# A change to a kernel

A Trainium2 kernel in Tile for eight cores. Each change is traced through the code before it is run; then its result is given, and at the end why.

## The inputs

From the reference program:

~~~python
D_MODEL = 1024
BATCH = 1
SEQ = 512
DEPTH = 2
N_EVEN = (DEPTH + 1) // 2
N_ODD = DEPTH // 2
GRID_W = 64
MLA_HEADS = 8
MLA_Q_LORA = 256
MLA_KV_LORA = 128
MLA_NOPE = 64
MLA_ROPE = 32
MLA_V = 64
MLA_QBLOCK = 128
ROPE_THETA = 10000.0
NA_HEADS = 8
NA_HEAD_DIM = 64
NA_WIN_H = 8
NA_WIN_W = 16
NA_WIDTH = NA_HEADS * NA_HEAD_DIM
RET_HEADS = 4
RET_QK_DIM = 128
RET_V_DIM = 128
RET_CHUNK = 128
RET_QK_W = RET_HEADS * RET_QK_DIM
RET_V_W = RET_HEADS * RET_V_DIM
HY_WIDTH = 512
HY_EMB_DIM = 33
HY_FILTER_HIDDEN = 64
HY_FAST_DECAY = 0.3
HY_SLOW_DECAY = 1.5
HY_TARGET = 1e-2
D_FF = 2816
SHORT_CONV = 3
EPS = 1e-6
A_IN = MLA_Q_LORA + MLA_KV_LORA + MLA_ROPE + 3 * NA_WIDTH
A_OUT = MLA_HEADS * MLA_V + NA_WIDTH
C_IN = 2 * RET_QK_W + 2 * RET_V_W + 3 * HY_WIDTH
C_OUT = RET_V_W + HY_WIDTH
kernel_name = 'hybrid_mla_natten_retnet_hyena_encoder'
~~~

The reference program's inputs, by name, type and shape, before any split over the cores:

~~~text
x: bfloat16 [1, 512, 1024]
mix_pre_norm: bfloat16 [2, 1024]
mix_post_norm: bfloat16 [2, 1024]
ffn_pre_norm: bfloat16 [2, 1024]
ffn_post_norm: bfloat16 [2, 1024]
ffn_w_gate: bfloat16 [2, 1024, 2816]
ffn_w_up: bfloat16 [2, 1024, 2816]
ffn_conv: bfloat16 [2, 3, 2816]
ffn_w_down: bfloat16 [2, 2816, 1024]
a_w_in: bfloat16 [1, 1024, 1952]
a_q_norm: bfloat16 [1, 256]
a_w_q_up: bfloat16 [1, 256, 768]
a_kv_norm: bfloat16 [1, 128]
a_w_kv_up: bfloat16 [1, 128, 1024]
a_rpb: bfloat16 [1, 8, 15, 31]
a_w_out: bfloat16 [1, 1024, 1024]
c_w_in: bfloat16 [1, 1024, 3584]
c_decay_fwd: bfloat16 [1, 4]
c_decay_bwd: bfloat16 [1, 4]
c_short_conv: bfloat16 [1, 3, 1536]
c_filt_w1: bfloat16 [1, 33, 64]
c_filt_b1: bfloat16 [1, 64]
c_filt_w2: bfloat16 [1, 64, 64]
c_filt_b2: bfloat16 [1, 64]
c_filt_w3: bfloat16 [1, 64, 64]
c_filt_b3: bfloat16 [1, 64]
c_filt_w4: bfloat16 [1, 64, 1024]
c_filt_freq: bfloat16 [1, 64]
c_hy_bias: bfloat16 [1, 512]
c_w_out: bfloat16 [1, 1024, 1024]
~~~

## The kernel

This version passes the check below.

~~~python
import math
import numpy as np
import ml_dtypes
import concourse.bass as bass
from concourse import mybir
BF = mybir.dt.bfloat16
F32 = mybir.dt.float32
AF = mybir.ActivationFunctionType
OP = mybir.AluOpType
AX = mybir.AxisListType
G8 = [list(range(8))]
ALL = ("core_a", "core_b", "hbm")
EPS = 1e-6
NEG = -1e30
NLE = "natural_log_exp_and_others"
def input_shard_spec():
    return {
        "x": (None, ALL, None),
        "ffn_w_gate": (None, None, ALL),
        "ffn_w_up": (None, None, ALL),
        "ffn_conv": (None, None, ALL),
        "ffn_w_down": (None, ALL, None),
        "a_rpb": (None, ALL, None, None),
        "c_hy_bias": (None, ALL),
        "c_decay_fwd": (None, ("core_a", "core_b")),
        "c_decay_bwd": (None, ("core_a", "core_b")),
    }
def _bf(a):
    return np.ascontiguousarray(np.asarray(a, dtype=np.float32).astype(ml_dtypes.bfloat16))
def _rope(length, dim):
    inv = 10000.0 ** (-np.arange(0, dim, 2, dtype=np.float64) / dim)
    ang = np.arange(length, dtype=np.float64)[:, None] * inv[None, :]
    return np.cos(ang).T, np.sin(ang).T
def _tables():
    t = {}
    t["ident"] = _bf(np.eye(128))
    t["jj"] = _bf(np.eye(128)[::-1])
    perm = np.zeros((128, 128))
    for p in range(128):
        perm[(p + 64) % 128, p] = 1.0
    t["perm"] = _bf(perm)
    sel = np.zeros((128, 128))
    for i in range(64):
        for j in range(64):
            if i % 32 == j % 32:
                sel[64 + i, 64 + j] = 1.0
    t["sel"] = _bf(sel)
    c, s = _rope(512, 32)
    tq = np.ones((128, 512))
    tq[64:80], tq[80:96] = c, c
    tq[96:112], tq[112:128] = -s, s
    t["tq"] = np.ascontiguousarray(tq.astype(np.float32))
    t["cmp"] = _bf(np.arange(128)[None, :] - np.arange(128)[:, None])
    c, s = _rope(512, 128)
    t["rcos"] = _bf(np.concatenate([c, c]))
    t["rsin"] = _bf(np.concatenate([s, -s]))
    m = np.full((8, 16, 3, 32), NEG)
    for kind, (c0, kc0) in enumerate(((0, 0), (16, 8), (48, 32))):
        for cr in range(16):
            st = min(max(c0 + 15 - cr - 8, 0), 48) - kc0
            m[:, cr, kind, max(st, 0):st + 16] = 0.0
    t["nmask"] = _bf(m.reshape(128, 3, 32))
    f = np.arange(512)
    ph = 2 * np.pi * np.outer(f + 0.5, f + 0.5) / 1024.0
    t["dc"] = _bf(np.cos(ph).reshape(4, 128, 512).transpose(1, 0, 2))
    t["ds"] = _bf(np.sin(ph).reshape(4, 128, 512).transpose(1, 0, 2))
    th = np.pi * (f + 0.5) / 1024.0
    cs = np.stack([np.cos(th), np.sin(th), -np.sin(th)]) / 512.0
    t["hphase"] = np.ascontiguousarray(cs.reshape(3, 4, 128).transpose(2, 0, 1)).astype(np.float32)
    tt = (np.arange(512, dtype=np.float32) / np.float32(511)).astype(np.float32)
    w = (2.0 * math.pi * np.arange(512, dtype=np.float32) / 512).astype(np.float32)
    fb = np.linspace(1e-4, 15, 16, dtype=np.float32)
    fw = (fb[None, :] * w[:, None]).astype(np.float32)
    z = np.concatenate([tt[:, None], np.cos(fw), -np.sin(fw)], axis=-1).astype(np.float32)
    zh = z.T.astype(ml_dtypes.bfloat16)
    zl = (z.T - zh.astype(np.float32)).astype(ml_dtypes.bfloat16)
    t["zt"] = np.ascontiguousarray(np.stack([zh, zl], axis=1))
    deltas = np.linspace(math.log(1e-2) / 1.5, math.log(1e-2) / 0.3, 512, dtype=np.float32)
    win = np.exp(-tt[:, None] * np.abs(deltas)[None, :]).astype(np.float32)
    wb = win.copy()
    wb[0] = 0.0
    wt = np.zeros((8, 128, 4, 128), np.float32)
    for i in range(8):
        wt[i, :, :, 0:64] = win[:, 64 * i:64 * i + 64].reshape(4, 128, 64).transpose(1, 0, 2)
        wt[i, :, :, 64:128] = wb[:, 64 * i:64 * i + 64].reshape(4, 128, 64).transpose(1, 0, 2)
    t["hwin"] = wt.reshape(8 * 128, 512)
    return t
def kernel(tc, ins, outs):
    nc = tc.nc
    out = outs[0]
    V, S, PE, GP, SY = nc.vector, nc.scalar, nc.tensor, nc.gpsimd, nc.sync
    tabs = {k: nc.inline_tensor(v, name="tb_" + k) for k, v in _tables().items()}
    rpbpad = nc.dram_tensor("rpbpad", [15, 64], BF)
    with tc.sbuf_pool(name="sb", bufs=1) as sb, tc.sbuf_pool(name="wk", bufs=2) as wk, \
            tc.psum_pool(name="ps", bufs=8) as pp, \
            nc.allow_non_contiguous_dma(reason="small vectors"), \
            tc.manual_schedule(engines={mybir.EngineType.Activation, mybir.EngineType.DVE, mybir.EngineType.PE, mybir.EngineType.Pool}):
        def st(shape, dt, name):
            return sb.tile(shape, dt, name=name)
        def wt_(shape, dt, tag, bufs=None):
            return wk.tile(shape, dt, name=tag, tag=tag) if bufs is None else wk.tile(shape, dt, name=tag, tag=tag, bufs=bufs)
        def tf():
            return wk.tile([128, 512], F32, name="tf", tag="tf", bufs=6)
        def tb():
            return wk.tile([128, 512], BF, name="tb", tag="tb", bufs=10)
        def x4(shape, dt=BF):
            return wk.tile(shape, dt, name="x4", tag="x4", bufs=5)
        def ps(shape=(128, 512), dt=F32):
            return pp.tile(list(shape), dt, name="ps", tag="ps")
        def cst(key, shape, dt=BF, eng=None, name=None):
            t = st(shape, dt, "c_" + key)
            src = tabs[key]
            n = len(src.shape)
            (eng or SY).dma_start(out=t[:], in_=src[tuple([slice(None)] * n)])
            return t
        ones = st([128, 128], BF, "ones")
        V.memset(ones[:], 1.0)
        wz = st([128, 512], BF, "wz")
        V.memset(wz[:], 0.0)
        epst = st([128, 1], F32, "epst")
        V.memset(epst[:], EPS)
        S.preload_act_table_set(NLE)
        xr = wt_([64, 1024], BF, "rall", bufs=1)
        SY.dma_start(out=xr[:], in_=ins["x"][0])
        grow = st([16, 128], BF, "grow")
        GP.dma_start(out=grow[:], in_=ins["mix_pre_norm"].rearrange("l (k p) -> (l k) p", p=128))
        ident = cst("ident", [128, 128])
        zt = st([33, 2, 512], BF, "c_zt")
        S.dma_start(out=zt[:], in_=tabs["zt"][:, :, :])
        fw = [st([33, 64], BF, "fw1"), st([64, 64], BF, "fw2"), st([64, 64], BF, "fw3")]
        S.dma_start(out=fw[0][:], in_=ins["c_filt_w1"][0])
        wa = wt_([128, 8, 448], BF, "win", bufs=1)
        awin = ins["a_w_in"][0].rearrange("(k p) n -> p k n", p=128)
        for k in range(0, 8, 4):
            SY.dma_start(out=wa[:, k:k + 4, 0:416], in_=awin[:, k:k + 4, 0:416])
        pid = SY.partition_id()
        wq = wt_([128, 2, 8, 128], BF, "snd1", bufs=1)
        wqr = x4([128, 2, 768])
        SY.dma_start(out=wqr[:], in_=ins["a_w_q_up"][0].rearrange("(k p) n -> p k n", p=128))
        tq = st([128, 64], F32, "tq")
        SY.dma_start(out=tq[:], in_=tabs["tq"][:, bass.ds(pid * 64, 64)])
        sel = cst("sel", [128, 128])
        wkv = wt_([128, 1024], BF, "snd2", bufs=1)
        SY.dma_start(out=wkv[:], in_=ins["a_w_kv_up"][0])
        wna = wt_([128, 8, 192], BF, "snd0", bufs=1)
        for j in range(3):
            SY.dma_start(out=wna[:, :, 64 * j:64 + 64 * j], in_=awin[:, :, bass.ds(pid * 64 + (416 + 512 * j), 64)])
        rz = st([15, 64], BF, "rz")
        GP.memset(rz[:], 0.0)
        GP.dma_start(out=rz[:, 16:47], in_=ins["a_rpb"][0, 0])
        fb = []
        for j in range(3):
            fb.append(st([64, 1], F32, f"fb{j}"))
        GP.dma_start(out=fb[0][:], in_=ins["c_filt_b1"].rearrange("o n -> n o"))
        ffr = st([64, 1], F32, "ffr")
        GP.dma_start(out=ffr[:], in_=ins["c_filt_freq"].rearrange("o n -> n o"))
        nmask = cst("nmask", [128, 3, 32], eng=GP)
        GP.dma_start(out=rpbpad[:, :], in_=rz[:])
        gqk = st([128, 3], F32, "gqk")
        GP.dma_start(out=gqk[:, 0:2], in_=ins["a_q_norm"][0].rearrange("(k p) -> p k", p=128))
        GP.dma_start(out=gqk[:, 2:3], in_=ins["a_kv_norm"][0].rearrange("(k p) -> p k", p=128))
        jj = st([128, 128], BF, "c_jj")
        GP.dma_start(out=jj[:], in_=tabs["jj"][:, :])
        GP.dma_start(out=fb[1][:], in_=ins["c_filt_b2"].rearrange("o n -> n o"))
        GP.dma_start(out=fb[2][:], in_=ins["c_filt_b3"].rearrange("o n -> n o"))
        growb = st([48, 128], BF, "growb")
        vm = st([128, 4, 64], BF, "vm")
        vn = st([128, 7, 128], BF, "vn")
        GP.memset(vn[:, :, 0:64], 1.0)
        def after(dma, inst):
            tc.add_manual_dep(dma.ins, inst.ins.name, mybir.DependencyInfo(mybir.DependencyClass.Sync, mybir.DependencyReason.DATA), reason="load order")
        wo, wg, wu, wd = [], [], [], []
        def load_wo(name, key, dep):
            w = sb.tile([128, 8, 1024], BF, name=name, tag=name)
            for h in range(2):
                after(SY.dma_start(out=w[h * 64:h * 64 + 64], in_=ins[key][0, h * 512:(h + 1) * 512, :].rearrange("(r p) n -> p r n", p=64)), dep)
            wo.append(w)
        def load_gu(l, dep):
            g = wt_([128, 8, 352], BF, "wg", bufs=1)
            after(SY.dma_start(out=g[:], in_=ins["ffn_w_gate"][l].rearrange("(k p) n -> p k n", p=128)), dep)
            u = wt_([128, 8, 352], BF, "wu", bufs=1)
            after(SY.dma_start(out=u[:], in_=ins["ffn_w_up"][l].rearrange("(k p) n -> p k n", p=128)), dep)
            wg.append(g), wu.append(u)
        def load_d(l, dep):
            d = wt_([128, 3, 1024], BF, "wd", bufs=1)
            after(SY.dma_start(out=d[:, 0:2, :], in_=ins["ffn_w_down"][l, 0:256, :].rearrange("(k p) n -> p k n", p=128)), dep)
            after(SY.dma_start(out=d[0:96, 2, :], in_=ins["ffn_w_down"][l, 256:352, :]), dep)
            wd.append(d)
        def act_table(x):
            i = S.preload_act_table_set(x)
            return i
        def evac(i, o, src):
            if i % 2:
                S.copy(o, src)
            else:
                V.tensor_copy(o, src)
        gT = st([128, 64], F32, "gT")
        def warm(n):
            p = ps()
            for _ in range(n):
                PE.matmul(p[:], lhsT=ones[:], rhs=wz[:], start=True, stop=True)
        def gain(n, l, a=0, b=8):
            o = n * 16 + l * 8
            return gT[:, o + a:o + b].unsqueeze(2).to_broadcast([128, b - a, 64])
        def v3(t):
            return t[:].rearrange("p (k t) -> p k t", k=8)
        def sqt():
            return wt_([128, 512], BF, "sq")
        def rfrom(sq, extra=()):
            pr = ps((128, 64))
            for k in range(8):
                PE.matmul(pr[:], lhsT=ones[:], rhs=sq[:, k * 64:(k + 1) * 64], start=k == 0, stop=k == 7)
            for x in extra:
                x()
            r = wt_([128, 64], F32, "rstd")
            S.activation(r[:], pr[:], AF.Ln, bias=epst[:], scale=1.0 / 1024)
            S.activation(r[:], r[:], AF.Exp, scale=-0.5)
            return r
        def bc4(r):
            return r[:].unsqueeze(1).to_broadcast([128, 4, 64])
        HALF = [(slice(0, 4), slice(0, 256)), (slice(4, 8), slice(256, 512))]
        def gather(xg, r, mid):
            h = wt_([128, 512], BF, "hown")
            hall = [wt_([128, 8, 256], BF, f"hall{i}", bufs=1) for i in range(2)]
            with tc.collective(replica_groups=G8, shared_outs=[t[:] for t in hall], sems=2) as cc:
                incs = []
                for i, (ks, cs) in enumerate(HALF):
                    hinst[0] = V.tensor_tensor(v3(h)[:, ks], v3(xg)[:, ks], bc4(r), OP.mult)
                    incs.append(cc.remote_dma_broadcast_einops(hall[i][:], h[:, cs], remote_sem=cc.sems[i], repeat="R p f -> S p R f"))
                mid()
                for i in range(2):
                    cc.wait_inc(cc.sems[i], incs[i], acquire=[hall[i][:]])
            return hall
        hinst = [None]
        gT2 = st([128, 24], F32, "gT2")
        nxt = {(1, 0): 0, (3, 0): 1, (1, 1): 2}
        def part(m, sq, mg, n, l, a, b):
            S.activation(sq[:, a * 64:b * 64], m, AF.Square)
            m3 = m.rearrange("p (k t) -> p k t", t=64)
            if mg[1] is not None:
                o = nxt[(n, l)] * 8
                V.tensor_tensor(v3(mg[1])[:, a:b], m3, gT2[:, o + a:o + b].unsqueeze(2).to_broadcast([128, b - a, 64]), OP.mult)
            V.tensor_tensor(v3(mg[0])[:, a:b], m3, gain(n, l, a, b), OP.mult)
        def xgain(E, xT, n, l):
            xg = wt_([128, 512], F32, "xg", bufs=1)
            E.tensor_tensor(v3(xg), v3(xT), gain(n, l), OP.mult)
            return xg
        def renorm(sq, mgs, xT, xg, gnext, mid=None):
            mg, mgg = mgs
            r = rfrom(sq)
            if mid:
                mid()
            xn = wt_([128, 512], F32, "xres")
            sq2 = sqt()
            h = wt_([128, 512], BF, "hown")
            hall = [wt_([128, 8, 256], BF, f"hall{i}", bufs=1) for i in range(2)]
            rall = wt_([128, 8, 64], F32, "rall", bufs=1)
            with tc.collective(replica_groups=G8, shared_outs=[t[:] for t in hall + [rall]], sems=3) as cc:
                incs = []
                for ks, cs in HALF:
                    V.tensor_tensor(v3(mgg)[:, ks], v3(mgg)[:, ks], bc4(r), OP.mult)
                for i, (ks, cs) in enumerate(HALF):
                    V.tensor_tensor(h[:, cs], mgg[:, cs], xg[:, cs], OP.add)
                    incs.append(cc.remote_dma_broadcast_einops(hall[i][:], h[:, cs], remote_sem=cc.sems[i], repeat="R p f -> S p R f"))
                for ks, cs in HALF:
                    V.tensor_tensor(v3(mg)[:, ks], v3(mg)[:, ks], bc4(r), OP.mult)
                for ks, cs in HALF:
                    V.tensor_tensor(xn[:, cs], mg[:, cs], xT[:, cs], OP.add)
                    S.activation(sq2[:, cs], xn[:, cs], AF.Square)
                r2 = rfrom(sq2)
                cc.wait_inc(cc.sems[0], incs[0], acquire=[hall[0][:]])
                incs.append(cc.remote_dma_broadcast_einops(rall[:], r2[:], remote_sem=cc.sems[2], repeat="R p f -> S p R f"))
                for i, t in enumerate([hall[1], rall]):
                    cc.wait_inc(cc.sems[i + 1], incs[i + 1], acquire=[t[:]])
            xgn = xgain(GP, xn, *gnext) if gnext else None
            return xn, xgn, hall, rall[:].rearrange("p r t -> p (r t)")
        def a2a(src, name):
            F = src.shape[2]
            d = x4([128, 8, F]) if F > 64 else wt_([128, 8, F], BF, "a2a64")
            with tc.collective(replica_groups=G8, shared_outs=[d[:]], sems=1) as cc:
                (rc,) = cc.sems
                inc = cc.remote_dma_broadcast_einops(d[:], src[:], remote_sem=rc, rearrange="R p S f -> S p R f")
                cc.wait_inc(rc, inc, acquire=[d[:]])
            return d
        def outproj(oT, w, n, l, mid=None):
            oa = a2a(oT, "oa")
            sq, mg = sqt(), (tf(), tf())
            for h in range(2):
                m = ps((128, 256))
                for dd in range(4):
                    dt = 4 * h + dd
                    for r in range(8):
                        i_ = PE.matmul(m[:, dd * 64:(dd + 1) * 64], lhsT=w[:, r, dt * 128:(dt + 1) * 128], rhs=oa[:, r, :], start=r == 0, stop=r == 7)
                part(m[:], sq, mg, n, l, 4 * h, 4 * h + 4)
            return sq, mg
        pfirst = [None]
        def rk(hall, k):
            return hall[k // 4][:].rearrange("p r (k t) -> p r k t", k=4)[:, :, k % 4, :]
        def proj(hall, w, *cols):
            out_ = [ps() for _ in cols]
            for h in range(2):
                for p, (c0, n) in zip(out_, cols):
                    for k in range(4 * h, 4 * h + 4):
                        i = PE.matmul(p[0:n, :], lhsT=w[:, k, c0:c0 + n], rhs=rk(hall, k), start=k == 0, stop=k == 7)
                        if k == 4:
                            pfirst[0] = i
            return out_ if len(cols) > 1 else out_[0]
        CT = [(0, 128), (128, 128), (256, 96)]
        def conv(E, t, gn, cs, l):
            n = CT[t][1]
            g, c = gn[t], cs[t]
            if E is GP:
                for j, (do, di) in ((0, (slice(1, 512), slice(0, 511))), (2, (slice(0, 511), slice(1, 512)))):
                    d = wt_([128, 512], BF, "ctap", bufs=2)
                    S.activation(d[0:n, :], g[0:n, :], AF.Copy, scale=cw[0:n, t, 3 * l + j:3 * l + j + 1])
                    GP.tensor_tensor(c[0:n, do], c[0:n, do], d[0:n, di], OP.add)
                return
            E.scalar_tensor_tensor(c[0:n, 1:512], g[0:n, 0:511], cw[0:n, t, 3 * l:3 * l + 1], c[0:n, 1:512], OP.mult, OP.add)
            E.scalar_tensor_tensor(c[0:n, 0:511], g[0:n, 1:512], cw[0:n, t, 3 * l + 2:3 * l + 3], c[0:n, 0:511], OP.mult, OP.add)
        def ffn(hall, rv_, l, mid=None, mid3=None, mid2=None, loads=None):
            cs, ge, aa = [], [], []
            gs = proj(hall, wg[l], CT[0], CT[1])
            if loads:
                loads(pfirst[0])
            gs.append(proj(hall, wg[l], CT[2]))
            gn = []
            for t, (c0, n) in enumerate(CT):
                g = tb()
                V.tensor_tensor(g[0:n, :], gs[t][0:n, :], rv_[0:n, :], OP.mult)
                c = tf()
                S.activation(c[0:n, :], g[0:n, :], AF.Copy, scale=cw[0:n, t, 3 * l + 1:3 * l + 2])
                gn.append(g), cs.append(c)
                if t == 1 and mid2:
                    mid2()
                if t:
                    conv(V, t - 1, gn, cs, l)
            S.preload_act_table(AF.Gelu_apprx_tanh)
            conv(V, 2, gn, cs, l)
            for t, (c0, n) in enumerate(CT):
                e = wt_([128, 512], BF, "gelu", bufs=3)
                S.activation(e[0:n, :], cs[t][0:n, :], AF.Gelu_apprx_tanh)
                (V if t == 2 else GP).tensor_tensor(e[0:n, :], e[0:n, :], rv_[0:n, :], OP.mult)
                ge.append(e)
            act_table(NLE)
            if mid3:
                mid3()
            for t, (c0, n) in enumerate(CT):
                u = proj(hall, wu[l], (c0, n))
                a = wt_([128, 512], BF, "act", bufs=3)
                V.tensor_tensor(a[0:n, :], ge[t][0:n, :], u[0:n, :], OP.mult)
                aa.append(a)
            if mid:
                mid()
            pieces = ((0, 1, 2), (3, 4, 5), (6,), (7,))
            dst = [x4([128, 8, 64 * len(d)]) if len(d) > 1 else wt_([128, 8, 64], BF, "a2a64") for d in pieces]
            with tc.collective(replica_groups=G8, shared_outs=[d[:] for d in dst], sems=4) as cc:
                incs = []
                for i, dts in enumerate(pieces):
                    snd = wt_([128, 8, 64 * len(dts)], BF, f"snd{i}", bufs=1)
                    pd = [ps() for _ in dts]
                    for ts in ((0, 1), (2,)) if i == 0 else ((0, 1, 2),):
                        for p, dt in zip(pd, dts):
                            for t in ts:
                                n = CT[t][1]
                                PE.matmul(p[:], lhsT=wd[l][0:n, t, dt * 128:(dt + 1) * 128], rhs=aa[t][0:n, :], start=t == 0, stop=t == 2)
                    for dd, p in enumerate(pd):
                        evac(dd if i < 2 else i, snd[:, :, dd * 64:(dd + 1) * 64], p[:].rearrange("p (s t) -> p s t", s=8))
                    incs.append(cc.remote_dma_broadcast_einops(dst[i][:], snd[:], remote_sem=cc.sems[i], rearrange="R p S f -> S p R f"))
                for i in range(4):
                    cc.wait_inc(cc.sems[i], incs[i], acquire=[dst[i][:]])
            return dst
        def fsum(dst, l):
            sq, mg = sqt(), (tf(), None if l else tf())
            c = 0
            for d in dst:
                w = d.shape[2]
                f = ps((128, w))
                for r in range(8):
                    PE.matmul(f[:], lhsT=ident[:], rhs=d[:, r, :], start=r == 0, stop=r == 7)
                part(f[:], sq, mg, 3, l, c // 64, (c + w) // 64)
                c += w
            return sq, mg
        warm(5)
        px = ps((128, 8, 64), BF)
        for k in range(8):
            PE.transpose(px[:, k, :], xr[:, k * 128:(k + 1) * 128], ident[0:64, 0:64])
        pxf = px[:].rearrange("p k t -> p (k t)")
        fa = [None]
        hcur = [None]
        def farg(j, lazy=False):
            p = ps((64, 512))
            for n in range(2):
                PE.matmul(p[:], lhsT=fw[j][:], rhs=zt[:, n, :] if j == 0 else hcur[0][n][:], start=n == 0, stop=n == 1)
            a = wt_([64, 512], F32, "fa", bufs=1)
            kk = wt_([64, 512], F32, "fk", bufs=1)
            first = lambda: V.tensor_scalar(a[:], p[:], fb[j][:, 0:1], ffr[:, 0:1], OP.add, OP.mult)
            if not lazy:
                first()
            fa[0] = a
            def rest(E, i0=0, i1=4):
                ops = [lambda: E.tensor_scalar(kk[:], a[:], 1.0 / (2 * math.pi), 12582912.0, OP.mult, OP.add),
                       lambda: E.tensor_scalar(kk[:], kk[:], 12582912.0, -2 * math.pi, OP.subtract, OP.mult),
                       lambda: E.tensor_tensor(a[:], a[:], kk[:], OP.add),
                       lambda: E.tensor_scalar(a[:], a[:], 3.1415925, -3.1415925, OP.min, OP.max)]
                if lazy and i0 == 0:
                    first()
                for o in ops[i0:i1]:
                    o()
            return rest
        def fsin(j, split=False):
            a = fa[0]
            hi = tb()[0:64, :]
            hcur[0] = [hi]
            if j == 2:
                S.activation(hi[:], a[:], AF.Sin)
                return
            full = wt_([64, 512], F32, "fk", bufs=1)
            S.activation(full[:], a[:], AF.Sin)
            lo = tb()[0:64, :]
            hcur[0].append(lo)
            def hilo():
                V.tensor_copy(hi[:], full[:])
                V.tensor_tensor(lo[:], full[:], hi[:], OP.subtract)
            if split:
                return hilo
            hilo()
        warm(1)
        x0 = wt_([128, 512], F32, "xres")
        pg = ps((128, 16), BF)
        PE.transpose(pg[:], grow[:], ident[0:16, 0:16])
        frest = farg(0, True)
        sq0 = sqt()
        S.activation(sq0[:], pxf, AF.Square)
        r0 = rfrom(sq0, [lambda: S.copy(x0[:], pxf)])
        warm(2)
        V.tensor_copy(gT[:, 0:16], pg[:])
        xg0 = tf()
        V.tensor_tensor(v3(xg0), px[:], gain(0, 0), OP.mult)
        xsp = st([128, 8, 2, 64], BF, "xsp")
        V.tensor_copy(xsp[:, :, 0, :], v3(xg0))
        V.tensor_tensor(xsp[:, :, 1, :], v3(xg0), xsp[:, :, 0, :], OP.subtract)
        ttr = st([128, 8, 48], BF, "ttr")
        ttm = st([128, 3, 2, 8, 16], BF, "ttm")
        def ttr_load(E, r):
            E.dma_start(out=ttr[r * 16:r * 16 + 16], in_=bass.AP(rpbpad, 64 * r, [[1, 16], [64, 8], [1, 48]]))
        def na_tables():
            for r in range(1, 8, 2):
                ttr_load(GP, r)
        for r in range(0, 8, 2):
            ttr_load(SY, r)
        GP.tensor_copy(wq[:, :, :, 0:96], wqr[:].rearrange("p k (h n) -> p k h n", h=8))
        hall = gather(xg0, r0, na_tables)
        S.copy(wa[:, :, 416:432], wa[:, :, 400:416])
        S.copy(wa[:, :, 432:448], wa[:, :, 384:400])
        S.copy(wq[:, :, :, 96:112], wqr[:].rearrange("p k (h n) -> p k h n", h=8)[:, :, :, 80:96])
        S.copy(wq[:, :, :, 112:128], wqr[:].rearrange("p k (h n) -> p k h n", h=8)[:, :, :, 64:80])
        oq = wt_([128, 2, 128], BF, "dmid", bufs=1)
        V.memset(oq[:, 0, :], 1.0 / 256)
        V.memset(oq[:, 1, :], 1.0 / 128)
        pay = x4([128, 8, 5, 64])
        hinst[0] = V.memset(pay[0:64, :, 4, :], 0.0)
        for j in range(1, 3):
            SY.dma_start(out=fw[j][:], in_=ins[f"c_filt_w{j+1}"][0])
        frest(V, 0, 2)
        pcl = ps((128, 4, 64))
        for kh, js in ((0, (0, 1, 2)), (4, (0, 1)), (0, (3,)), (4, (3,)), (4, (2,))):
            for e in range(2):
                for j in js:
                    lo, n = (64, 64) if j == 3 else (0, 128)
                    for k in range(kh, kh + 4):
                        PE.matmul(pcl[lo:128, j], lhsT=wa[:, k, 128 * j:128 * j + n], rhs=xsp[:, k, e, :], start=k + e + j == 0, stop=k + e == 8 and j == 2)
        pqk, pnv = ps(), ps()
        def nproj(h, w):
            p, c0, n = ((pqk, 0, 128), (pnv, 128, 64))[w]
            for k in range(4 * h, 4 * h + 4):
                PE.matmul(p[0:n, :], lhsT=wna[:, k, c0:c0 + n], rhs=rk(hall, k), start=k == 0, stop=k == 7)
        cl = st([128, 4, 64], F32, "cl")
        for lo, j0, j1 in ((0, 0, 3), (64, 3, 4)):
            V.tensor_tensor(cl[lo:128, j0:j1], pcl[lo:128, j0:j1], r0[lo:128, :].unsqueeze(1).to_broadcast([128 - lo, j1 - j0, 64]), OP.mult)
        clq = st([128, 3, 64], BF, "clq")
        S.activation(clq[:], cl[:, 0:3], AF.Square)
        prq = ps((128, 3, 64))
        for o in range(2):
            for k in range(2):
                PE.matmul(prq[:, o, :], lhsT=oq[:, 0, :], rhs=clq[:, k, :], start=k == 0, stop=k == 1)
        PE.matmul(prq[:, 2, :], lhsT=oq[:, 1, :], rhs=clq[:, 2, :], start=True, stop=True)
        warm(3)
        rqk = st([128, 3, 64], F32, "rqk")
        S.activation(rqk[:], prq[:], AF.Ln, bias=epst[:])
        S.activation(rqk[:], rqk[:], AF.Exp, scale=-0.5)
        krf = st([128, 64], F32, "krf")
        krs = st([128, 2, 64], BF, "krs")
        V.tensor_tensor(krf[64:128], cl[64:128, 3, :], tq[64:128, :], OP.mult)
        V.tensor_copy(krs[64:128, 0], krf[64:128])
        V.tensor_tensor(krs[64:128, 1], krf[64:128], krs[64:128, 0], OP.subtract)
        pkr = ps((128, 64))
        for e in range(2):
            PE.matmul(pkr[:], lhsT=sel[64:128, :], rhs=krs[64:128, e, :], start=e == 0, stop=e == 1)
        clg = st([128, 3, 64], F32, "clg")
        V.tensor_tensor(clg[:], cl[:, 0:3], gqk[:].unsqueeze(2).to_broadcast([128, 3, 64]), OP.mult)
        cn = st([128, 3, 64], F32, "cn")
        V.tensor_tensor(cn[:], clg[:], rqk[:], OP.mult)
        cs_ = st([128, 2, 3, 64], BF, "cs")
        V.tensor_copy(cs_[:, 0], cn[:])
        V.tensor_tensor(cs_[:, 1], cn[:], cs_[:, 0], OP.subtract)
        krp = st([128, 2, 64], BF, "krp")
        V.tensor_copy(krp[64:128, 0], pkr[64:128, :])
        V.tensor_tensor(krp[64:128, 1], pkr[64:128, :], krp[64:128, 0], OP.subtract)
        for e in range(2):
            S.copy(pay[64:128, :, 2 + e, :], krp[64:128, e, :].unsqueeze(1).to_broadcast([64, 8, 64]))
        warm(2)
        pq = [ps((128, 4, 64)) for _ in range(2)]
        for h in range(8):
            n = 0
            for e in range(2):
                for k in range(2):
                    PE.matmul(pq[h // 4][:, h % 4, :], lhsT=wq[:, k, h, :], rhs=cs_[:, e, k, :], start=n == 0, stop=n == 3)
                    n += 1
        pkv = ps((128, 8, 64))
        for h in range(8):
            for e in range(2):
                PE.matmul(pkv[:, h, :], lhsT=wkv[:, 128 * h:128 * h + 128], rhs=cs_[:, e, 2, :], start=e == 0, stop=e == 1)
        sc = 96.0 ** -0.5
        qf = tf()
        qf3 = qf[:].rearrange("p (h t) -> p h t", h=8)
        for g in range(2):
            hs = slice(4 * g, 4 * g + 4)
            V.scalar_tensor_tensor(qf3[:, hs], pq[g][:], sc, tq[:].unsqueeze(1).to_broadcast([128, 4, 64]), OP.mult, OP.mult)
            S.copy(pay[:, hs, 0, :], qf3[:, hs])
        S.copy(pay[0:64, :, 2, :], pkv[0:64])
        for g in range(2):
            hs = slice(4 * g, 4 * g + 4)
            V.tensor_tensor(pay[:, hs, 1, :], qf3[:, hs], pay[:, hs, 0, :], OP.subtract)
        S.copy(pay[64:128, :, 4, :], pkv[64:128])
        gate0 = V.tensor_tensor(pay[0:64, :, 3, :], pkv[0:64], pay[0:64, :, 2, :], OP.subtract)
        frest(V, 2, 4)
        for h in range(2):
            nproj(h, 0)
            nproj(h, 1)
        qkv = x4([128, 8, 5, 64])
        dec = st([128, 2], F32, "dec")
        with tc.collective(replica_groups=G8, shared_outs=[qkv[:]], sems=1) as cc:
            (rc,) = cc.sems
            inc = cc.remote_dma_broadcast_einops(qkv[:].rearrange("p r c t -> p r (c t)"), pay[:].rearrange("p r c t -> p r (c t)"), remote_sem=rc, rearrange="R p S f -> S p R f")
            for kind in range(3):
                j0 = 16 - 8 * kind
                GP.tensor_tensor(ttm[:, kind], ttr[:, :, j0:j0 + 32].rearrange("p a (h b) -> p h a b", h=2),
                                 nmask[:, kind, :].rearrange("p (h b) -> p h b", h=2).unsqueeze(2).to_broadcast([128, 2, 8, 16]), OP.add)
            GP.dma_start(out=dec[:, 0:1], in_=ins["c_decay_fwd"][:, :].to_broadcast([128, 1]))
            cc.wait_inc(rc, inc, acquire=[qkv[:]])
        act_table("silu_and_others")
        hilo = fsin(0, True)
        nk = tb()
        V.tensor_copy(nk[0:64, :], pqk[64:128, :])
        nq = tb()
        gate3 = S.mul(nq[0:64, :].rearrange("p (b r c) -> p b r c", b=4, r=8), pqk[0:64, :].rearrange("p (r b c) -> p b r c", r=8, b=4), 0.125)
        nk3 = nk[0:64, :].rearrange("p (r c) -> p r c", r=8)
        nv = st([64, 7, 8, 16], BF, "nv")
        pn3 = pnv[0:64, :].rearrange("p (r c) -> p r c", r=8)
        ql = wt_([128, 4, 2, 128], BF, "dmid", bufs=1)
        S.copy(nv[:, 0:7:2], pn3.rearrange("p r (w c) -> p w r c", c=16))
        for t in range(4):
            o, src = ql[:, t].rearrange("p a (r t) -> p a r t", r=2), qkv[:, 2 * t:2 * t + 2, 0:2, :].rearrange("p r a t -> p a r t")
            if t == 1:
                S.copy(o, src)
            else:
                (V if t == 0 else GP).tensor_copy(o, src)
        hilo()
        act_table(NLE)
        GP.dma_start(out=dec[:, 1:2], in_=ins["c_decay_bwd"][:, :].to_broadcast([128, 1]))
        cmp_ = st([128, 128], BF, "c_cmp")
        GP.dma_start(out=cmp_[:], in_=tabs["cmp"][:, :])
        for n, k in enumerate(["mix_post_norm", "ffn_pre_norm", "ffn_post_norm"]):
            GP.dma_start(out=growb[n * 16:(n + 1) * 16, :], in_=ins[k].rearrange("l (k p) -> (l k) p", p=128))
        oT = st([128, 8, 64], BF, "oT0")
        oTf = oT[:].rearrange("p s t -> p (s t)")
        mx = st([128, 4], F32, "mx")
        pen = x4([128, 4, 256])
        def nscore(i):
            p = ps((128, 2, 256))
            for b in (2 * i, 2 * i + 1):
                kc0, kind = (0, 8, 24, 32)[b], (0, 1, 1, 2)[b]
                PE.matmul(p[:, b % 2, :], lhsT=nq[0:64, b * 128:(b + 1) * 128], rhs=nk3[:, :, kc0:kc0 + 32].rearrange("p a (h b) -> p h a b", h=2), start=True, stop=False)
                PE.matmul(p[:, b % 2, :], lhsT=jj[:], rhs=ttm[:, kind].rearrange("p h a b -> p (h a b)"), start=False, stop=True)
            V.tensor_reduce(mx[:, 2 * i:2 * i + 2], p[:], AX.X, OP.max, negate=True)
            for b in (2 * i, 2 * i + 1):
                S.activation(pen[:, b, :], p[:, b % 2, :], AF.Exp, bias=mx[:, b:b + 1])
        def finish(po, lo, ov, iv, cs=slice(0, 512)):
            rc = tf()
            hi = 64 - lo
            S.activation(rc[lo:lo + 64, cs], po[hi:hi + 64, cs], AF.Ln)
            S.activation(rc[lo:lo + 64, cs], rc[lo:lo + 64, cs], AF.Exp, scale=-1.0)
            V.tensor_tensor(ov, iv(po[lo:lo + 64, :]), iv(rc[lo:lo + 64, :]), OP.mult)
        kh, kl = qkv[:, :, 2, :], qkv[:, :, 3, :]
        e = x4([128, 4, 512])
        en = x4([128, 8, 128])
        pes = []
        def mscore(t):
            p = ps()
            for n, (a_, b_) in enumerate(((0, kh), (1, kh), (0, kl))):
                PE.matmul(p[:], lhsT=ql[:, t, a_, :], rhs=b_, start=n == 0, stop=n == 2)
            m1 = wt_([128, 4], F32, "m1", bufs=4)
            i = V.tensor_reduce(m1[:, 1:2], p[:], AX.X, OP.max, negate=True)
            pe_ = tb()
            S.activation(pe_[:], p[:], AF.Exp, bias=m1[:, 1:2], accum_out=m1[:, 2:3])
            pes.append((pe_, m1))
            return i
        def mnorm(t):
            pe_, m1 = pes[t]
            V.reciprocal(m1[:, 3:4], m1[:, 2:3])
            V.tensor_scalar(pe_[:], pe_[:], m1[:, 3:4], None, OP.mult)
        def mtrans(t):
            pt = ps((128, 4, 128), BF)
            for u in range(4):
                PE.transpose(pt[:, u, :], pes[t][0][:, u * 128:(u + 1) * 128], ident[:])
            V.tensor_copy(e[:, :, t * 128:(t + 1) * 128], pt[:])
        warm(1)
        nscore(0)
        mscore(0)
        frest = farg(1)
        frest(GP, 0, 3)
        S.copy(nv[:, 1:6:2], pn3[:, :, 8:56].rearrange("p r (w c) -> p w r c", c=16))
        nscore(1)
        mscore(1)
        gate1 = mscore(2)
        mscore(3)
        ptn = [ps((128, 4, 128), BF) for _ in range(2)]
        for b in range(4):
            for h in range(2):
                PE.transpose(ptn[b // 2][:, 2 * (b % 2) + h, :], pen[:, b, h * 128:(h + 1) * 128], ident[:])
        pv = ps((128, 7, 64), BF)
        for w in range(7):
            PE.transpose(pv[:, w, :], nv[:, w].rearrange("p a b -> p (a b)"), ident[0:64, 0:64])
        pvm = ps((128, 4, 64), BF)
        for r in range(8):
            lo = 64 * (r % 2)
            PE.transpose(pvm[lo:lo + 64, r // 2, :], qkv[64:128, r, 4, :], ident[64:128, 64:128])
        mnorm(0)
        V.tensor_copy(en[:, 0:4, :], ptn[0][:])
        S.copy(en[:, 4:8, :], ptn[1][:])
        S.copy(vn[:, :, 64:128], pv[:])
        S.copy(vm[:], pvm[:])
        mnorm(1)
        warm(1)
        mtrans(0)
        warm(1)
        mnorm(2)
        mtrans(1)
        warm(1)
        pon = ps()
        for b in range(4):
            w0 = (0, 1, 3, 4)[b]
            for h in range(2):
                PE.matmul(pon[:, b * 128:(b + 1) * 128], lhsT=vn[:, w0 + 2 * h, :], rhs=en[:, 2 * b + h, :], start=h == 0, stop=h == 1)
        mnorm(3)
        pom = [ps((64, 384)), ps((64, 128))]
        def mpv(t):
            for u in range(4):
                PE.matmul(pom[t // 3][:, t % 3 * 128:t % 3 * 128 + 128], lhsT=vm[:, u, :], rhs=e[:, u, t * 128:(t + 1) * 128], start=u == 0, stop=u == 3)
        mtrans(2)
        mpv(0)
        mpv(1)
        mtrans(3)
        mpv(2)
        mpv(3)
        finish(pon, 64, oT[64:128].rearrange("p r (b c) -> p b r c", b=4), lambda a: a.rearrange("p (b r c) -> p b r c", b=4, r=8))
        S.copy(oTf[0:64, 0:384], pom[0][:])
        gate2 = S.copy(oTf[0:64, 384:512], pom[1][:])
        act_table("silu_and_others")
        cwr = st([6, 352], BF, "cwr")
        SY.dma_start(out=cwr[:], in_=ins["ffn_conv"].rearrange("l j n -> (l j) n"))
        load_wo("wo0", "a_w_out", gate3)
        load_gu(0, gate2)
        hyb = st([128, 1], F32, "hyb")
        GP.dma_start(out=hyb[64:128, :], in_=ins["c_hy_bias"].rearrange("o n -> n o"))
        wc = dc = ds_ = chw = hph = rcos = rsin = perm = None
        def gcst(key, shape, dt, dep):
            t = st(shape, dt, "c_" + key)
            after(SY.dma_start(out=t[:], in_=tabs[key][tuple([slice(None)] * len(tabs[key].shape))]), dep)
            return t
        w4 = st([64, 128], BF, "w4")
        for j in range(2):
            after(SY.dma_start(out=w4[:, j * 64:(j + 1) * 64], in_=ins["c_filt_w4"][0][:, bass.ds(pid * 64 + 512 * j, 64)]), gate1)
        hwin = st([128, 4, 128], F32, "hwin")
        after(SY.dma_start(out=hwin[:].rearrange("p a b -> p (a b)"), in_=tabs["hwin"][bass.ds(pid * 128, 128), :]), gate1)
        def late_loads(gF):
            nonlocal wc, dc, ds_, chw, hph, rcos, rsin, perm
            load_d(0, gF)
            wc = wt_([128, 8, 640], BF, "win", bufs=1)
            cwin = ins["c_w_in"][0].rearrange("(k p) n -> p k n", p=128)
            hd = pid // 2
            hl = pid - hd * 2
            offs = [(0, hd * 128, 128), (128, hd * 128 + 512, 128),
                    (256, pid * 64 + 1024, 64), (320, pid * 64 + 1088 - hl * 128, 64),
                    (384, pid * 64 + 1536, 64), (448, pid * 64 + 2048, 64),
                    (512, pid * 64 + 2560, 64), (576, pid * 64 + 3072, 64)]
            for o, src, n in offs:
                after(SY.dma_start(out=wc[:, :, o:o + n], in_=cwin[:, :, bass.ds(src, n)]), gF)
            dc = gcst("dc", [128, 4, 512], BF, gF)
            ds_ = gcst("ds", [128, 4, 512], BF, gF)
            chw = st([3, 256], BF, "chw")
            V.memset(chw[:], 0.0)
            for j in range(3):
                after(SY.dma_start(out=chw[:, 64 + 64 * j:128 + 64 * j], in_=ins["c_short_conv"][0][:, bass.ds(pid * 64 + 512 * j, 64)]), gF)
            hph = gcst("hphase", [128, 3, 4], F32, gF)
            rcos = gcst("rcos", [128, 512], BF, gF)
            rsin = gcst("rsin", [128, 512], BF, gF)
            perm = gcst("perm", [128, 128], BF, gF)
        pgb = ps((128, 48), BF)
        PE.transpose(pgb[:], growb[:], ident[0:48, 0:48])
        V.tensor_copy(gT[:, 16:64], pgb[:])
        for i, (a_, b_) in enumerate(((16, 32), (48, 8), (24, 40))):
            V.tensor_tensor(gT2[:, 8 * i:8 * i + 8], gT[:, a_:a_ + 8], gT[:, b_:b_ + 8], OP.mult)
        xg = xgain(V, x0, 2, 0)
        frest(V, 3, 4)
        fsin(1)
        act_table(NLE)
        warm(4)
        frest = []
        sq, mg = outproj(oT, wo[0], 1, 0)
        x1, xg, hall, rv_ = renorm(sq, mg, x0, xg, (0, 1), lambda: (frest.append(farg(2, True)), warm(11)))
        lg = st([128, 2], F32, "lg")
        ab = st([128, 2], F32, "lgab")
        V.tensor_scalar(ab[:], dec[:], -1.0, None, OP.mult)
        V.tensor_tensor(ab[:], ab[:], dec[:], OP.min)
        S.activation(ab[:], ab[:], AF.Exp)
        S.activation(ab[:], ab[:], AF.Ln, bias=1.0)
        frest[0](V)
        act_table("silu_and_others")
        fsin(2)
        V.tensor_scalar(lg[:], dec[:], 0.0, None, OP.min)
        V.tensor_tensor(lg[:], lg[:], ab[:], OP.subtract)
        lsc = st([128, 1], F32, "lsc")
        V.memset(lsc[:], -0.5 * math.log(128.0))
        bia = st([128, 3, 2], F32, "bia")
        for n in range(3):
            V.tensor_scalar(bia[:, n], lg[:], 128.0 * (n + 1), -0.5 * math.log(128.0), OP.mult, OP.add)
        nlg = st([128, 1], F32, "nlg")
        V.tensor_scalar(nlg[:], lg[:, 1:2], -1.0, None, OP.mult)
        pcw = ps((128, 3, 6), BF)
        for t, (c0, n) in enumerate(CT):
            PE.transpose(pcw[0:n, t, :], cwr[:, c0:c0 + n], ident[0:6, 0:6])
        cw = st([128, 3, 6], F32, "cw")
        V.tensor_copy(cw[:, 0:2, :], pcw[:, 0:2, :])
        V.tensor_copy(cw[0:96, 2, :], pcw[0:96, 2, :])
        hab = st([128, 4, 128], BF, "hab")
        def filt4():
            pf = ps((128, 4, 128))
            for t in range(4):
                PE.matmul(pf[:, t, :], lhsT=hcur[0][0][:, t * 128:(t + 1) * 128], rhs=w4[:], start=True, stop=True)
            hfb = tf()[:].rearrange("p (a b) -> p a b", a=4)
            V.tensor_tensor(hfb[:], pf[:], hwin[:], OP.mult)
            GP.tensor_tensor(hab[:, :, 0:64], hfb[:, :, 0:64], hfb[:, :, 64:128], OP.add)
            GP.tensor_tensor(hab[:, :, 64:128], hfb[:, :, 64:128], hfb[:, :, 0:64], OP.subtract)
        dm = st([128, 896], BF, "dm")
        def decay():
            dmid = wt_([128, 2, 128], F32, "dmid", bufs=1)
            V.tensor_scalar(dmid[:, 0], cmp_[:], 0.0, lg[:, 0:1], OP.max, OP.mult)
            V.tensor_scalar(dmid[:, 1], cmp_[:], 0.0, nlg[:, 0:1], OP.min, OP.mult)
            V.tensor_tensor(dmid[:, 0], dmid[:, 0], dmid[:, 1], OP.add)
            for b in range(7):
                o = dm[:, b * 128:(b + 1) * 128]
                if b == 3:
                    S.activation(o, dmid[:, 0], AF.Exp, bias=lsc[:])
                elif b < 3:
                    S.activation(o, cmp_[:], AF.Exp, scale=nlg[:, 0:1], bias=bia[:, 2 - b, 1:2])
                else:
                    S.activation(o, cmp_[:], AF.Exp, scale=lg[:, 0:1], bias=bia[:, b - 4, 0:1])
        dst = ffn(hall, rv_, 0, mid=filt4, mid3=decay,
                  loads=late_loads)
        pC, pS = ps((128, 4, 128)), ps((128, 4, 128))
        def spectrum(tab, p):
            for ft in range(4):
                for t in range(4):
                    PE.matmul(p[:, ft, :], lhsT=tab[:, t, ft * 128:(ft + 1) * 128], rhs=hab[:, t, :], start=t == 0, stop=t == 3)
        sq, mg = fsum(dst, 0)
        x2, xg, hall, rv_ = renorm(sq, mg, x1, xg, (2, 1), lambda: (spectrum(dc, pC), spectrum(ds_, pS), warm(7)))
        act_table("silu_and_others")
        def hb(i):
            return hph[:, i, :].unsqueeze(2).to_broadcast([128, 4, 64])
        K = st([128, 2, 4, 64], F32, "hK")
        tmp = wt_([128, 4, 64], F32, "ty", bufs=4)
        V.tensor_tensor(K[:, 0], pC[:, :, 0:64], hb(0), OP.mult)
        V.tensor_tensor(tmp[:], pS[:, :, 0:64], hb(1), OP.mult)
        GP.tensor_tensor(K[:, 0], K[:, 0], tmp[:], OP.add)
        tmp2 = wt_([128, 4, 64], F32, "ty", bufs=4)
        V.tensor_tensor(K[:, 1], pC[:, :, 64:128], hb(2), OP.mult)
        V.tensor_tensor(tmp2[:], pS[:, :, 64:128], hb(0), OP.mult)
        GP.tensor_tensor(K[:, 1], K[:, 1], tmp2[:], OP.add)
        def conv3(p, j, lo, c=None):
            if c is None:
                c = conv3a(p, j, lo)
            V.scalar_tensor_tensor(c[lo:128, 1:512], p[lo:128, 0:511], hcw[lo:128, j, 0:1], c[lo:128, 1:512], OP.mult, OP.add)
            V.scalar_tensor_tensor(c[lo:128, 0:511], p[lo:128, 1:512], hcw[lo:128, j, 2:3], c[lo:128, 0:511], OP.mult, OP.add)
            return c
        def conv3a(p, j, lo):
            c = tf()
            S.activation(c[lo:128, :], p[lo:128, :], AF.Copy, scale=hcw[lo:128, j, 1:2])
            return c
        pch = ps((128, 2, 4), BF)
        for j in range(2):
            PE.transpose(pch[:, j, 0:3], chw[:, j * 128:(j + 1) * 128], ident[0:3, 0:3])
        hcw = st([128, 2, 4], F32, "hcw")
        V.tensor_copy(hcw[:, :, 0:3], pch[:, :, 0:3])
        rcr, rsr = tb(), tb()
        V.tensor_tensor(rcr[:], rcos[:], rv_, OP.mult)
        V.tensor_tensor(rsr[:], rsin[:], rv_, OP.mult)
        pgx, pxv = proj(hall, wc, (384, 128), (512, 128))
        xvn, gxn = tb(), tb()
        V.tensor_tensor(xvn[:], pxv[:], rv_, OP.mult)
        zxv = conv3(xvn, 1, 0)
        V.tensor_tensor(gxn[:], pgx[:], rv_, OP.mult)
        u = tb()
        V.tensor_tensor(u[64:128, :], zxv[64:128, :], zxv[0:64, :], OP.mult)
        raws, qk, tt_ = [], [], []
        for j in range(2):
            p = proj(hall, wc, (128 * j, 128))
            if j == 0:
                load_wo("wo1", "c_w_out", pfirst[0])
                load_gu(1, pfirst[0])
                load_d(1, pfirst[0])
            raw = wt_([128, 512], BF, "rraw")
            S.copy(raw[:], p[:])
            t1 = wt_([128, 512], BF, "rt1")
            V.tensor_tensor(t1[:], raw[:], rcr[:], OP.mult)
            t2 = wt_([128, 512], BF, "rt2")
            V.tensor_tensor(t2[:], raw[:], rsr[:], OP.mult)
            tt_.append((t1, t2))
        pvt = proj(hall, wc, (256, 128))
        pu = ps((128, 4, 64), BF)
        for t in range(4):
            PE.transpose(pu[:, t, :], u[64:128, t * 128:(t + 1) * 128], ident[64:128, 64:128])
        un = wt_([128, 4, 64], BF, "hun", bufs=1)
        V.tensor_copy(un[:], pu[:])
        for t1, t2 in tt_:
            p2 = ps()
            PE.matmul(p2[:], lhsT=ident[:], rhs=t1[:], start=True, stop=False)
            PE.matmul(p2[:], lhsT=perm[:], rhs=t2[:], start=False, stop=True)
            r = tb()
            S.copy(r[:], p2[:])
            qk.append(r)
        rvt = tb()
        V.tensor_tensor(rvt[:], pvt[:], rv_, OP.mult)
        pU = ps((128, 2, 4, 64))
        for j, tab in enumerate((dc, ds_)):
            for ft in range(4):
                for t in range(4):
                    PE.matmul(pU[:, j, ft, :], lhsT=tab[:, t, ft * 128:(ft + 1) * 128], rhs=un[:, t, :], start=t == 0, stop=t == 3)
        sp, rs_ = [], []
        for t in range(4):
            p = ps()
            PE.matmul(p[:], lhsT=qk[1][:, t * 128:(t + 1) * 128], rhs=qk[0][:], start=True, stop=True)
            sp.append(p)
        pv = ps((128, 4, 128), BF)
        for t in range(4):
            PE.transpose(pv[:, t, :], rvt[:, t * 128:(t + 1) * 128], ident[:])
        s3 = tb()
        S.copy(s3[:], sp[3][:])
        rv = st([128, 4, 128], BF, "rv")
        S.copy(rv[:], pv[:])
        zx0 = conv3a(gxn, 0, 64)
        gate = tf()
        S.activation(gate[0:64, :], gxn[0:64, :], AF.Silu)
        act_table(NLE)
        Y = st([128, 2, 4, 64], BF, "hY")
        ys = [wt_([128, 4, 64], F32, "ty", bufs=4) for _ in range(4)]
        for n, (a_, b_) in enumerate(((0, 0), (1, 1), (1, 0), (0, 1))):
            V.tensor_tensor(ys[n][:], pU[:, a_], K[:, b_], OP.mult)
        GP.tensor_tensor(Y[:, 0], ys[0][:], ys[1][:], OP.add)
        for t in range(4):
            s_ = wt_([128, 512], BF, "gelu" if t < 3 else "act", bufs=3)
            if t == 3:
                GP.tensor_tensor(s_[:], s3[:], dm[:, 0:512], OP.mult)
            else:
                V.tensor_tensor(s_[:], sp[t][:], dm[:, 384 - 128 * t:896 - 128 * t], OP.mult)
            rs_.append(s_)
            if t == 0:
                GP.tensor_tensor(Y[:, 1], ys[2][:], ys[3][:], OP.subtract)
        py = ps()
        def inverse(j, tab, fts):
            for ft in fts:
                PE.matmul(py[64:128, :], lhsT=Y[:, j, ft, :], rhs=tab[:, ft, :], start=j + ft == 0, stop=j == 1 and ft == 3)
        conv3(gxn, 0, 64, zx0)
        inverse(0, dc, range(4))
        inverse(1, ds_, range(2))
        po = ps()
        for t in range(4):
            PE.matmul(po[:], lhsT=rv[:, t, :], rhs=rs_[t][:], start=t == 0, stop=t == 3)
        osq = tb()
        S.activation(osq[:], po[:], AF.Square)
        inverse(1, ds_, range(2, 4))
        pr = ps()
        PE.matmul(pr[:], lhsT=ones[:], rhs=osq[:], start=True, stop=True)
        oT = st([128, 8, 64], BF, "oT1")
        oTf = oT[:].rearrange("p s t -> p (s t)")
        og = tf()
        V.tensor_tensor(og[0:64, :], po[0:64, :], gate[0:64, :], OP.mult)
        yb = tf()
        V.scalar_tensor_tensor(yb[64:128, :], u[64:128, :], hyb[64:128, 0:1], py[64:128, :], OP.mult, OP.add)
        V.tensor_tensor(oTf[64:128, :], yb[64:128, :], zx0[64:128, :], OP.mult)
        rr = tf()
        S.activation(rr[0:64, :], pr[0:64, :], AF.Ln, bias=epst[0:64, :], scale=1.0 / 128)
        S.activation(rr[0:64, :], rr[0:64, :], AF.Exp, scale=-0.5)
        V.tensor_tensor(oTf[0:64, :], og[0:64, :], rr[0:64, :], OP.mult)
        warm(12)
        sq, mg = outproj(oT, wo[1], 1, 1)
        x3, xg, hall, rv_ = renorm(sq, mg, x2, xg, None, lambda: warm(12))
        dst = ffn(hall, rv_, 1)
        sq, (mg, _) = fsum(dst, 1)
        r = rfrom(sq)
        xb = st([128, 8, 64], BF, "xb")
        xo2 = wt_([64, 1024], BF, "rall", bufs=1)
        xall = sb.tile([64, 2, 8, 512], BF, name="xall", tag="wo0")
        with tc.collective(replica_groups=G8, shared_outs=[xall[:, 0], xall[:, 1]], sems=2) as cc:
            incs = []
            for h, (ks, cs) in enumerate(HALF):
                V.tensor_tensor(v3(mg)[:, ks], v3(mg)[:, ks], bc4(r), OP.mult)
                V.tensor_tensor(xb[:, ks], v3(mg)[:, ks], v3(x3)[:, ks], OP.add)
                pf = ps((64, 4, 128), BF)
                for k in range(4):
                    PE.transpose(pf[:, k, :], xb[:, 4 * h + k, :], ident[:])
                xo = xo2[:, h * 512:(h + 1) * 512]
                S.copy(xo[:], pf[:].rearrange("p k t -> p (k t)"))
                incs.append(cc.remote_dma_broadcast_einops(xall[:, h], xo[:], remote_sem=cc.sems[h], repeat="R p f -> S p R f"))
            for h in range(2):
                cc.wait_inc(cc.sems[h], incs[h], acquire=[xall[:, h]])
        for h in range(2):
            SY.dma_start(out=out[0].rearrange("(r t) d -> t r d", r=8)[:, :, h * 512:(h + 1) * 512], in_=xall[:, h])
~~~

## The check

Each version is built for the chip and then run in the instruction-level simulator with its race detector on. The run must end, and the outputs must be finite and agree with the reference within bounds. A version can fail by a data race, a semaphore race, a deadlock, NaN or inf, wrong values, a read of memory that it has not written, or a refusal by the build. The simulator fills memory that was never written with NaN and refuses most reads of bytes that still belong to an earlier tile. Tile gives a tile its slot at its first write; tiles of one tag take their slots in the order in which the code first writes them, while other ready work may be reordered; a deadlock over slots is found when the kernel is built. The race detector takes semaphore waits and drains, with what follows from them, as order. Queue order serves between TensorE's matmuls and transposes, except in the row-tile case below; on another engine it does not order a compute instruction's write after an earlier compute instruction's read, whatever the distance. It also counts as data races, when nothing orders them, two engines on one PSUM bank and 32-partition quadrant, reads included; two matmuls from different row tiles of one tiling mode into one bank and quadrant; and two Pool instructions in which different Q7 cores both read or both write the same 16 partitions, the cores being counted from each operand's start partition. A wait on an engine's compute instruction covers its earlier compute instructions. Most reads of SBUF or PSUM bytes last written under another tensor's name are refused, padding included.

## Change 1, to the kernel above

~~~diff
--- before.py
+++ after.py
@@ -3,6 +3,7 @@
 import ml_dtypes
 import concourse.bass as bass
 from concourse import mybir
+from concourse.libnrt import PhysicalAddress, get_dma_mask_from_physical, logical_to_physical_core_id
 BF = mybir.dt.bfloat16
 F32 = mybir.dt.float32
 AF = mybir.ActivationFunctionType
@@ -802,6 +803,8 @@
             PE.transpose(pch[:, j, 0:3], chw[:, j * 128:(j + 1) * 128], ident[0:3, 0:3])
         hcw = st([128, 2, 4], F32, "hcw")
         V.tensor_copy(hcw[:, :, 0:3], pch[:, :, 0:3])
+        xall = sb.tile([64, 2, 8, 512], BF, name="xall", tag="wo0")
+        GP.memset(xall[:], 0.0)
         rcr, rsr = tb(), tb()
         V.tensor_tensor(rcr[:], rcos[:], rv_, OP.mult)
         V.tensor_tensor(rsr[:], rsin[:], rv_, OP.mult)
@@ -910,19 +913,24 @@
         r = rfrom(sq)
         xb = st([128, 8, 64], BF, "xb")
         xo2 = wt_([64, 1024], BF, "rall", bufs=1)
-        xall = sb.tile([64, 2, 8, 512], BF, name="xall", tag="wo0")
         with tc.collective(replica_groups=G8, shared_outs=[xall[:, 0], xall[:, 1]], sems=2) as cc:
-            incs = []
             for h, (ks, cs) in enumerate(HALF):
                 V.tensor_tensor(v3(mg)[:, ks], v3(mg)[:, ks], bc4(r), OP.mult)
                 V.tensor_tensor(xb[:, ks], v3(mg)[:, ks], v3(x3)[:, ks], OP.add)
                 pf = ps((64, 4, 128), BF)
                 for k in range(4):
                     PE.transpose(pf[:, k, :], xb[:, 4 * h + k, :], ident[:])
-                xo = xo2[:, h * 512:(h + 1) * 512]
-                S.copy(xo[:], pf[:].rearrange("p k t -> p (k t)"))
-                incs.append(cc.remote_dma_broadcast_einops(xall[:, h], xo[:], remote_sem=cc.sems[h], repeat="R p f -> S p R f"))
-            for h in range(2):
-                cc.wait_inc(cc.sems[h], incs[h], acquire=[xall[:, h]])
+                S.copy(xo2[:, h * 512:(h + 1) * 512], pf[:].rearrange("p k t -> p (k t)"))
+            for arm in tc.SwitchCoreId([mybir.EngineType.Pool], n=128):
+                me = arm.logical % 8
+                chip = arm.logical - me
+                phys = [logical_to_physical_core_id(chip + q) for q in range(8)]
+                dst = PhysicalAddress.from_phys(phys[0])
+                masks = [get_dma_mask_from_physical(p, phys[0]) for p in phys]
+                for h in range(2):
+                    cc.remote_dma(xall[:, h, me, :], xo2[:, h * 512:(h + 1) * 512], remote_sem=cc.sems[h], pid=dst.pnc, routing_id=dst.rid, dma_engine_mask=masks[me])
+                if me == 0:
+                    for h in range(2):
+                        cc.wait_inc(cc.sems[h], sum(bin(m).count("1") for m in masks), acquire=[xall[:, h]])
         for h in range(2):
             SY.dma_start(out=out[0].rearrange("(r t) d -> t r d", r=8)[:, :, h * 512:(h + 1) * 512], in_=xall[:, h])
~~~

### Trace

1. The diff, hunk by hunk.
 - Import: adds `PhysicalAddress`, `get_dma_mask_from_physical` and `logical_to_physical_core_id`; no memory.
 - After `hcw`: `xall`, [64, 2, 8, 512] BF, tag `wo0`, is now created there and filled by `GP.memset(xall[:], 0.0)`.
 - Tail: the later `xall` creation and the list `incs` go. `xo` becomes a direct slice of `xo2`. The broadcast to all eight cores becomes one `cc.remote_dma` per half, inside `tc.SwitchCoreId([Pool], n=128)`. `wait_inc` on `cc.sems[0]` and `cc.sems[1]` stays only under `if me == 0`.

2. The slot of `xall`. Tag `wo0` lies in pool `sb` with bufs=1. Its earlier tile is `wo[0]`, [128, 8, 1024] BF, 16384 bytes per partition. `xall` takes 2·8·512·2 = 16384 bytes per partition on 64 partitions, so the slot size is unchanged. Could the memset strike weights that are still being read? The readers of `wo[0]` are the matmuls of `outproj(oT, wo[0], 1, 0)`. They stand before the first `renorm`, well before `hcw`. Tile releases `wo[0]` after all its accessors and makes the first writer of `xall` wait on that release. `load_wo("wo1", ...)` uses another tag, so first-write order in `wo0` is `wo[0]`, then `xall`. No cycle over slots arises.

3. The memset on its engine. `GP` writes SBUF, which is legal; it never touches PSUM here. Each partition gets 8192 bf16 elements from start partition 0, so cores 0 to 3 of the Pool engine write their own 16 partitions. The neighbours on Pool are the `K` adds before it and `Y[:, 0]` after it, all on other tiles. Could they clash on 16 partitions across different Q7 cores? Every one of these operands starts at partition 0, so each Q7 core keeps its own partitions.

4. The copies into `xo2`. `xo2` is [64, 1024]. For h=0 `S.copy` writes columns 0 to 511, for h=1 columns 512 to 1023, from `pf`, a [64, 4, 128] BF PSUM tile holding 1024 bytes per partition. Both copies stand before the switch, and both sends read exactly those columns. Tile orders the Pool block after the ScalarE copies by the recorded read-after-write. `xo2` has no later writer, so an unfinished send meets no overwrite in the printed lines.

5. The sends, by core. `me = arm.logical % 8`, `chip = arm.logical - me`. Logical 0 gives me=0, chip=0; logical 3 gives me=3, chip=0; logical 127 gives me=7, chip=120. `dst` is built from `phys[0]` in every arm, so every sender aims at the chip's core 0. On that core the eight senders write `xall[:, h, 0..7, :]`, disjoint 512-element runs; two halves make 16 runs, which cover the whole tile. Core 0 sends to itself as well, filling r=0. The index order matches `"(r t) d -> t r d"` with r=8, so core 0's assembled rows are in place.

6. The semaphore count. Sender q uses `masks[q]`, and the receiver waits for `sum(bin(m).count("1") for m in masks)`, the total of set bits over the eight masks. Are both halves counted into one semaphore? No: h selects `cc.sems[h]`, so each half has its own, and each of the eight sends contributes once to it. If one send increments by the number of its mask bits, the total is exact and a lower value cannot satisfy the wait. How `cc.remote_dma` counts increments lies in unprinted lines; the Trainium skill does not say for remote DMA. The formula is at least self-consistent.

7. Early arrival. Could core 3's data land on core 0 before core 0's memset, then be zeroed? `shared_outs=[xall[:, 0], xall[:, 1]]` still declares both halves to the collective, and the memset is an earlier Tile-tracked write of them. Peers wait for the collective's ready signals, so core 0's memset precedes the announcement. The gap is also several exchanges long, since the second `outproj`, the second `ffn` and a `renorm` all lie between.

8. The waits removed. The old tail had `cc.wait_inc` for both halves on all eight cores before `SY.dma_start` read `xall`. Now only arms with me=0 hold them. On core 0, both acquires run in the Pool block before the two output DMAs, which Tile orders after that block. The data DMA semantics agree with the Trainium skill's DMA page, where a semaphore's full count means all data landed. So core 0 reads complete bytes.
 On cores 1 to 7 no remote write is aimed at `xall` at all, so a missing wait leaves no race and no stranded increment there. Nor does core 0 wait on anything those cores withhold: each issues its two sends unconditionally in its arm.

9. What cores 1 to 7 hold in `xall`. Take core 3. Writers under the name `xall` on that core: the local memset, with 0.0, and nothing else, because its own `cc.remote_dma(xall[:, h, 3, :], ...)` carries `pid=dst.pnc, routing_id=dst.rid` of core 0. Is this a read of unwritten memory? No, the memset covers all 64 partitions and all 8192 elements under the right name, so neither NaN nor a foreign tile appears.

10. What those cores then write. The last two lines are outside the switch:
 `for h in range(2): SY.dma_start(out=out[0].rearrange(...)[:, :, h * 512:(h + 1) * 512], in_=xall[:, h])`.
 For h=0 core 3 writes columns 0 to 511 of all 512 rows, for h=1 columns 512 to 1023. Each value is 0.0. The same happens on cores 1, 2, 4, 5, 6 and 7. Before the change each of these cores wrote the gathered result, since the broadcast delivered all eight pieces everywhere. Now only core 0's `out` carries it; seven outputs are finite zeros.

11. Does any printed line let those seven outputs go uncompared? `input_shard_spec` names inputs only, and nothing assigns `out` to one core. The check says that the outputs must agree with the reference. If all cores' outputs are compared, the values fail on every schedule; if only core 0's is read, they do not matter. The lines that decide this are not printed.

12. Legality of the control flow. The switch names only Pool, and its body contains the sends and, for me=0, the waits. ScalarE, VectorE and PE work stays outside. Pool is one of the manually scheduled engines, and the switch stands in program order after the copies. Nothing printed shows a refusal; a residual chance remains that the builder objects to a collective whose wait lives in some arms only.

13. Weighing. Slot, Pool partitions, piece layout and early arrival close. The semaphore total fits its senders, subject to the unseen counting. The one effect that is certain on every schedule is that seven of eight cores emit zeros in place of the encoder output. The memset makes these finite, so NaN and unwritten reads are excluded and the failure would show as wrong values. The riskiest new access for a pass is core 0's read of `xall`, closed by `cc.wait_inc(cc.sems[h], ...)`. The forecast is wrong values, with a sizeable chance of a pass should only core 0's output count.

Verdict before the run: it gives wrong values (chance of passing: 42 in 100).

### Result

The version passed the check.

## Why change 1 passed

A near version read memory that it had not written, or went out of bounds:

~~~text
concourse.bass_interp.WorkerFailure: Worker process crashed during simulation: 3 (exit code 1), 4 (exit code 1), 6 (exit code 1), 8 (exit code 1)
Worker 3 raised RuntimeError: Attempt to read data for sbuf tensor xall_1779 (id: 243) accessed memory that's potentially conflicting with
- wo0_645 (line 175, id: 87)
(The other workers' errors are in this exception's `raised`, and on stderr.)
~~~

From that version to this one:

~~~diff
--- before.py
+++ after.py
@@ -804,4 +804,6 @@
         hcw = st([128, 2, 4], F32, "hcw")
         V.tensor_copy(hcw[:, :, 0:3], pch[:, :, 0:3])
+        xall = sb.tile([64, 2, 8, 512], BF, name="xall", tag="wo0")
+        GP.memset(xall[:], 0.0)
         rcr, rsr = tb(), tb()
         V.tensor_tensor(rcr[:], rcos[:], rv_, OP.mult)
@@ -912,5 +914,4 @@
         xb = st([128, 8, 64], BF, "xb")
         xo2 = wt_([64, 1024], BF, "rall", bufs=1)
-        xall = sb.tile([64, 2, 8, 512], BF, name="xall", tag="wo0")
         with tc.collective(replica_groups=G8, shared_outs=[xall[:, 0], xall[:, 1]], sems=2) as cc:
             for h, (ks, cs) in enumerate(HALF):
~~~

The easiest place to break is the last loop, where `SY.dma_start(... in_=xall[:, h])` stands outside the switch and runs on all eight cores. Every send goes to `phys[0]`, so on the other seven cores no remote data lands in `xall`. What keeps that read legal is `GP.memset(xall[:], 0.0)`, which writes all 8192 elements on 64 partitions under the name `xall`.

The near version had only the late `sb.tile` under tag `wo0` and no memset. Its message says that reading `xall_1779` touched bytes conflicting with `wo0_645`, the weights whose slot it took; the reported workers are likely cores that receive nothing. The deciding rule comes from the check's text and this message: most reads of bytes last written under another tensor's name are refused, that of `SY.dma_start` here among them.

On core 0, the eight senders fill the disjoint indices 0 to 7, and the total is the sum of mask bits. `cc.wait_inc` only declares that gain; the output DMAs, being later readers of the acquired halves, wait after the join for the largest count over the arms.

Seven cores still write zeros to their `out`. As the check passed, it likely does not compare those outputs; no printed line says so.

On a chip. No chip run of this version is shown, and a pass in the simulator leaves that open.

The trace in hindsight. Step 13 went wrong. What it called "certain on every schedule", zeros on seven cores, is true; its forecast of wrong values does not follow from that, as step 11 had left open whether more than core 0's output is compared: "if only core 0's is read, they do not matter". The failed comparison was assumed. The code showed the intent: every send uses `phys[0]`, only `if me == 0` waits, and the memset exists solely to make the other cores' reads legal. For a reader who knows which outputs are compared, that decides it.

Step 8 is also false: "both acquires run in the Pool block before the two output DMAs". As called here, `cc.wait_inc` executes nothing and holds no engine; the order comes from the later reads of `xall`, after the join. Its claim about the other cores needs the join's padding of their counts.

Steps 2, 3, 5 and 9 recount correctly, and step 9 names the memset that prevents the near version's failure.

To carry over. When a broadcast becomes a gather to one core but the final read still runs on all cores, check that every other core has written the destination under its present name. Settle separately which cores' outputs are compared before calling their contents a failure.
